# A change to a kernel

A Trainium2 kernel in Tile. Each change is traced through the code before it is run; then its result is given, and at the end why.

## The inputs

From the reference program:

~~~python
D_MODEL = 1024
BATCH = 1
SEQ = 256
DEPTH = 4
DEC_BATCH = 8
DEC_SEQ = 4
PAST_LEN = 2048
PAGE_SIZE = 128
N_MIXERS = 3
N_RET = (DEPTH + 2) // 3
N_SSD = (DEPTH + 1) // 3
N_GDN = DEPTH // 3
RET_HEADS = 4
RET_DK = D_MODEL // RET_HEADS
RET_DV = 2 * RET_DK
RET_QK = RET_HEADS * RET_DK
RET_V = RET_HEADS * RET_DV
RET_IN = 2 * RET_QK + 2 * RET_V
ROPE_BASE = 10000.0
SSD_INNER = 2 * D_MODEL
SSD_HEADDIM = 64
SSD_HEADS = SSD_INNER // SSD_HEADDIM
SSD_GROUPS = 8
SSD_STATE = 128
SSD_CONV_DIM = SSD_INNER + 2 * SSD_GROUPS * SSD_STATE
SSD_IN = SSD_INNER + SSD_CONV_DIM + SSD_HEADS
SSD_NORM_GROUP = SSD_INNER // SSD_GROUPS
GDN_KH = 8
GDN_VH = 16
GDN_DK = 128
GDN_DV = 128
GDN_KD = GDN_KH * GDN_DK
GDN_V = GDN_VH * GDN_DV
GDN_CONV_DIM = 2 * GDN_KD + GDN_V
GDN_IN = GDN_CONV_DIM + GDN_V + 2 * GDN_VH
CONV_W = 4
D_FF = 4 * D_MODEL
CHUNK = 64
RMS_EPS = 1e-6
kernel_name = "hybrid_retention_ssd_gdn_decoder_step"
~~~

The reference program's inputs, by name, type and shape:

~~~text
x_prompt: float32 [1, 256, 1024]
x_sample: float32 [8, 4, 1024]
state_ret: float32 [2, 8, 4, 256, 512]
state_ssd: float32 [1, 8, 32, 64, 128]
state_ssd_conv: float32 [1, 8, 3, 4096]
state_gdn: float32 [1, 8, 16, 128, 128]
state_gdn_conv: float32 [1, 8, 3, 4096]
norm_mix: float32 [4, 1024]
norm_mlp: float32 [4, 1024]
norm_final: float32 [1024]
ret_w_in: float32 [2, 1024, 6144]
ret_w_out: float32 [2, 2048, 1024]
ssd_w_in: float32 [1, 1024, 6176]
ssd_conv_w: float32 [1, 4, 4096]
ssd_conv_b: float32 [1, 4096]
ssd_dt_bias: float32 [1, 32]
ssd_a_log: float32 [1, 32]
ssd_d: float32 [1, 32]
ssd_norm: float32 [1, 2048]
ssd_w_out: float32 [1, 2048, 1024]
gdn_w_in: float32 [1, 1024, 6176]
gdn_conv_w: float32 [1, 4, 4096]
gdn_dt_bias: float32 [1, 16]
gdn_a_log: float32 [1, 16]
gdn_norm: float32 [1, 128]
gdn_w_out: float32 [1, 2048, 1024]
mlp_w_up: float32 [4, 1024, 4096]
mlp_w_down: float32 [4, 4096, 1024]
~~~

## The kernel

This version passes the check below. Parts that the changes do not touch are left out, as marked.

~~~python
import itertools
import numpy as np
from contextlib import ExitStack, nullcontext
import concourse.bass as bass
import concourse.tile as tile
from concourse import mybir
F32 = mybir.dt.float32
F32R = mybir.dt.float32r
I32 = mybir.dt.int32
AF = mybir.ActivationFunctionType
ALU = mybir.AluOpType
PSUM = bass.MemoryType.PSUM
D = 1024
SEQ = 256
DB, DS = 8, 4
NS = DB * DS
T = SEQ + NS
# ... lines 18 to 25 left out
RET_H, SSD_H, GDN_H = 4, 32, 16
# ... lines 27 to 29 left out
def make_consts():
# ... lines 31 to 65 left out
    sel = np.zeros((128, 2))
# ... lines 67 to 85 left out
    s4 = sj & (jx[:, None] == jx[None, :])
# ... lines 87 to 93 left out
    lms = [s4 & (jt[:, None] // (2 * n) == jt[None, :] // (2 * n)) & ((jt // n % 2)[:, None] == 1) & ((jt // n % 2)[None, :] == 0)
# ... lines 95 to 98 left out
    u1 = np.zeros((128, 2, 128), f)
# ... lines 100 to 104 left out
def run(gen):
    for _ in gen:
        pass
class K:
    def __init__(self, ctx, tc, I, O, C, layers):
        self.tc, self.nc, self.I, self.O, self.C = tc, tc.nc, I, O, C
# ... lines 111 to 114 left out
        E = ctx.enter_context
        self.const = E(tc.tile_pool(name="const", bufs=1))
        self.xp = E(tc.tile_pool(name="xp", bufs=1))
        self.raw = E(tc.tile_pool(name="raw", bufs=2))
        self.wsp = E(tc.tile_pool(name="wsp", bufs=4))
        self.actp = E(tc.tile_pool(name="actp", bufs=1))
        self.tmp = E(tc.tile_pool(name="tmp", bufs=3))
        self.psd = E(tc.tile_pool(name="psd", bufs=3, space=PSUM))
        self.psm = E(tc.tile_pool(name="psm", bufs=5, space=PSUM))
        def cload(name, shape=None, src=None):
            a = I[name] if src is None else src
            t = self.const.tile(list(a.shape) if shape is None else shape, F32, name="c_" + name)
            nc.sync.dma_start(t, a)
            return t
# ... lines 129 to 136 left out
        nc, I = self.nc, self.I
# ... lines 138 to 144 left out
        ps = self.ps("pv")
# ... lines 146 to 152 left out
    def ps(self, name, tag="m"):
        return self.psm.tile([128, 512], F32, name=name, tag=tag, bufs=2 if tag == "s" else 3)
# ... lines 155 to 158 left out
    def dense(self, xh, xl, w, evac, pre=None):
        nc, tc = self.nc, self.tc
        n, kt = w.shape[1], len(xh)
        cw = 2048 // kt
        sw = 1024 // kt
        for c0 in range(0, n, cw):
            cn = min(cw, n - c0)
            if pre is None:
                raw = self.raw.tile([128, kt, cn], F32, name="raw", tag="raw")
                with self.tc.high_priority(HP):
                    step = cn if self.started or c0 else sw
                    for s0 in range(0, cn, step):
                        nc.sync.dma_start(raw[:, :, s0:s0 + step],
                                          w[:, c0 + s0:c0 + s0 + step].rearrange("(k p) n -> p k n", p=128))
            else:
                raw = pre
            for s0 in range(0, cn, sw):
                sn = min(sw, cn - s0)
                hs, ls = [], []
                for kh in range(0, kt, kt // 2):
                    wh = self.wsp.tile([128, kt // 2, sn], F32R, name="wh", tag="wh")
                    wl = self.wsp.tile([128, kt // 2, sn], F32R, name="wl", tag="wl")
                    src = raw[:, kh:kh + kt // 2, s0:s0 + sn]
                    with self.tc.high_priority(HP):
                        nc.scalar.copy(wh, src)
                        first = self.hold.pop(0) if self.hold else None
                        with tc.issue_after(first.ins) if first else nullcontext():
                            nc.vector.tensor_tensor(out=wl, in0=src, in1=wh, op=ALU.subtract)
                    hs += [wh[:, k] for k in range(kt // 2)]
                    ls += [wl[:, k] for k in range(kt // 2)]
                for o in range(0, sn, 128):
                    os = slice(o, min(o + 128, sn))
                    self.ahead -= 1
                    if 0 <= self.ahead < 2:
                        ps = self.ps("psd", "s")[:, 0:T]
                    else:
                        ps = self.psd.tile([128, T], F32, name="psd", tag="d")
                    po = ps[:os.stop - o]
                    for k in range(kt):
                        nc.tensor.matmul(po, lhsT=hs[k][:, os], rhs=xh[k], start=(k == 0), stop=False)
                        nc.tensor.matmul(po, lhsT=hs[k][:, os], rhs=xl[k], start=False, stop=False)
                        self.last_mm = nc.tensor.matmul(po, lhsT=ls[k][:, os], rhs=xh[k], start=False,
                                                        stop=(k == kt - 1))
                    evac((c0 + s0 + o) // 128, ps)
                    yield kt * 3 * 0.124
# ... lines 204 to 223 left out
    def split(self, src, hi, lo):
        nc = self.nc
        nc.scalar.copy(hi, src)
        nc.vector.tensor_tensor(out=lo, in0=src, in1=hi, op=ALU.subtract)
    def rsqrt(self, ms, rows=slice(0, 128)):
        n = ms.shape[1]
        y = self.tmp.tile([128, 10], F32, name="rs_y", tag="rs_y", bufs=4)[:, 0:n]
        self.nc.gpsimd.tensor_tensor(out=y[rows], in0=ms[rows], in1=self.mhalf[rows].broadcast_to([rows.stop - rows.start, n]),
                                     op=ALU.pow)
        return y
    def norm_apply(self, rb):
        nc, nx = self.nc, self.nx
        for k in range(KT):
# ... lines 237 to 239 left out
            h = self.xp.tile([128, T], F32R, name=f"xh{k}", tag=f"xh{k}")
            l = self.xp.tile([128, T], F32R, name=f"xl{k}", tag=f"xl{k}")
            nc.scalar.activation(h, t, AF.Copy, scale=g)
# ... lines 243 to 247 left out
    def norm_add(self, k):
# ... lines 249 to 252 left out
        if k == KT - 1:
            sq = self.tf288("sq")
            nc.scalar.activation(sq, x, AF.Square)
            nc.vector.tensor_tensor(out=acc, in0=acc, in1=sq, op=ALU.add)
        if nx["g0"] < 64:
            h = self.xp.tile([128, T], F32R, name=f"xh{k}", tag=f"xh{k}")
            l = self.xp.tile([128, T], F32R, name=f"xl{k}", tag=f"xl{k}")
            nc.scalar.activation(h, x, AF.Copy, scale=g)
# ... lines 261 to 263 left out
        else:
            h = self.xp.tile([128, T], F32, name=f"xg{k}", tag=f"xh{k}")
            l = None
            if k < KT - 1:
                nc.scalar.activation(h, x, AF.Copy, scale=g)
            else:
                nc.vector.tensor_scalar(out=h, in0=x, scalar1=g, scalar2=None, op0=ALU.mult)
        nx["h"].append(h)
        nx["l"].append(l)
# ... lines 273 to 275 left out
        elif k < KT - 1:
            sq = self.tf288("sq")
            nc.scalar.activation(sq, x, AF.Square)
            nc.gpsimd.tensor_tensor(out=acc, in0=acc, in1=sq, op=ALU.add)
    def tok_rstd(self, acc, n, eps=EPS):
        nc = self.nc
        m = 3 * len(acc)
        ps = self.ps("ps_st", "s")
# ... lines 284 to 288 left out
        nc.vector.tensor_scalar(out=ms, in0=ps[:, 0:m], scalar1=1.0 / n, scalar2=eps, op0=ALU.mult, op1=ALU.add)
        return self.rsqrt(ms)
    def bcast(self, r, c):
        nc = self.nc
        ps = self.ps("ps_bc", "s")
        for g, (lo, hi) in enumerate(((0, 128), (128, 256), (256, 288))):
            rhs = self.ident if g < 2 else self.ident[:, 96:128]
            nc.tensor.matmul(ps[:, lo:hi], lhsT=r[:, 3 * c + g:3 * c + g + 1].broadcast_to([128, 128]), rhs=rhs,
                             start=True, stop=True)
        return ps
    def norm_finish(self):
        nc = self.nc
        r = self.tok_rstd([self.nx["acc"]], D)
        ps = self.bcast(r, 0)
        rb = self.xp.tile([128, T], F32, name="rb", tag="rb", bufs=2)
        nc.scalar.copy(rb, ps[:, 0:T])
        return rb
    def mixer(self, li):
        kind, j, i = self.layers[li]
        ctx = ExitStack()
        gen = (self.retention, self.ssd, self.gdn)[kind](ctx, j, i)
        next(gen)
        return ctx, gen
# ... lines 312 to 317 stand in the diff
            with tc.high_priority(1000):
                for h in range(2):
                    hs = slice(h * D // 2, (h + 1) * D // 2)
                    nc.sync.dma_start(xt[:, :, hs], I["x_prompt"][0].rearrange("(a p) d -> p a d", p=128)[:, :, hs])
                v = self.t128("norm_tok")[:32]
# ... lines 323 to 325 left out
                ps = self.ps("pv")
# ... lines 327 to 329 left out
            for k in range(KT):
                ps = self.ps("ps_x")
                ks = slice(k * 128, (k + 1) * 128)
# ... lines 333 to 339 left out
        next(cur[1])
        next(cur[1])
        for li in range(len(self.layers)):
            ctx, gen = cur
            run(gen)
# ... lines 345 to 350 left out
            with tc.tile_pool(name=f"mlp{i}", bufs=2) as mp:
                self.mlp(mp, i, 64 if last else self.layers[li + 1][2] * 8, None if last else cur[1])
        r = self.tok_rstd([self.nx["acc"]], D)
        with tc.tile_pool(name="fin", bufs=1) as fp:
# ... lines 355 to 357 left out
            for hlf in range(2):
                hs = slice(hlf * 512, (hlf + 1) * 512)
                for g, (lo, n) in enumerate(((0, 128), (128, 128), (256, 32))):
# ... lines 361 to 371 left out
                    else:
                        nc.scalar.activation(y[:n, g, hs], ps[:n, 0:512], AF.Copy, scale=sc[:n])
                nc.sync.dma_start(O["y_prompt"][0].rearrange("(a p) d -> p a d", p=128)[:, :, hs], y[:, 0:2, hs])
            for t in range(DS):
                nc.scalar.dma_start(O["y_sample"][:, t, :], y[t * DB:(t + 1) * DB, 2])
    def act_tiles(self):
        h = [self.actp.tile([128, T], F32R, name=f"ah{k}", tag=f"ah{k}") for k in range(KT)]
        l = [self.actp.tile([128, T], F32R, name=f"al{k}", tag=f"al{k}") for k in range(KT)]
        return h, l
    def add_out(self, k, ps):
        self.nc.vector.tensor_tensor(out=self.x[k], in0=self.x[k], in1=ps, op=ALU.add)
    def mlp(self, mp, i, nxt, consts):
        nc, I = self.nc, self.I
# ... lines 385 to 390 stand in the diff
                v = mp.tile([128, T], F32, name="v", tag="v")
                a = mp.tile([128, T], F32, name="a", tag="a")
                nc.scalar.activation(v, ps, AF.Relu)
# ... lines 394 to 400 stand in the diff
                nc.vector.tensor_tensor(out=rb2, in0=rb, in1=rb, op=ALU.mult)
            if q in (0, 2) and consts:
                next(consts)
            if q == 3:
                self.norm_start(nxt)
            def down(o, ps):
                t = self.t288("dn")
                nc.vector.tensor_tensor(out=t, in0=ps, in1=rb2, op=ALU.mult)
                e = nc.vector if q == 3 and o >= KT - 2 else nc.gpsimd
# ... lines 410 to 416 stand in the diff
    def w_out(self, w, m, act, i):
        if m == 3:
            self.norm_start(32 + i * 8)
        def ev(o, ps):
            self.add_out(o, ps)
            if m == 3:
                self.norm_add(o)
        yield from self.dense(act[0], act[1], w[m * 512:(m + 1) * 512, :], ev)
    def units(self, proj, chain, gate, fin, w, i, side=None):
# ... lines 426 to 436 left out
        run(proj(0))
# ... lines 438 to 445 left out
        run(out(3))
    def silu_gate(self, pool, ps, rb, tag):
# ... lines 448 to 455 left out
        nc.scalar.activation(th, gh, AF.Tanh, scale=0.5)
        nc.vector.scalar_tensor_tensor(out=sg, in0=th, scalar=1.0, in1=gh, op0=ALU.add, op1=ALU.mult)
        return sg
    def retention(self, ctx, j, i):
        nc, tc, I, O, C = self.nc, self.tc, self.I, self.O, self.C
        E = ctx.enter_context
# ... lines 462 to 471 left out
        nc.scalar.copy(rsum, istk)
        yield
        yield
        rp = E(tc.tile_pool(name=f"ret{i}", bufs=1))
        xh, xl = self.nx["h"], self.nx["l"]
        rb = cr = sr = None
        units = {}
        def proj(h):
# ... lines 480 to 482 left out
            for which, dst in ((0, q), (1, kk)):
                def ev(o, ps):
# ... lines 485 to 493 left out
                    else:
# ... lines 495 to 498 left out
                        nc.gpsimd.tensor_tensor(out=dst[:, 1], in0=dst[:, 1], in1=b, op=ALU.add)
                yield from self.dense(xh, xl, w[:, which * 1024 + h * 256:which * 1024 + (h + 1) * 256], ev)
# ... lines 501 to 511 left out
        def scan(h):
# ... lines 513 to 537 left out
            vst = rp.tile([128, 512], F32R, name="vst", tag="vst")
# ... lines 539 to 556 left out
            kst = rp.tile([128, 256], F32, name="kst", tag="kst")
# ... lines 558 to 603 left out
            for bp in range(4):
                S = rp.tile([128, 2, 2, 512], F32, name="S", tag="S", bufs=2)
# ... lines 606 to 612 left out
                for b in range(2):
# ... lines 614 to 616 left out
                    for z in range(2):
                        up = self.ps("ps_up")
# ... lines 619 to 655 left out
    def conv_setup(self, pool, w, buf):
# ... lines 657 to 659 left out
        with self.tc.tile_pool(name="bt", bufs=2) as bp:
# ... lines 661 to 750 left out
        V = nc.vector
        V.scalar_tensor_tensor(out=a, in0=x, scalar=-1.0, in1=x, op0=ALU.mult, op1=ALU.max)
        nc.scalar.activation(u, a, AF.Exp, scale=-1.0)
        V.tensor_scalar(out=a, in0=u, scalar1=2.0, scalar2=None, op0=ALU.add)
        V.reciprocal(a, a)
        V.tensor_tensor(out=s, in0=u, in1=a, op=ALU.mult)
        V.tensor_tensor(out=s2, in0=s, in1=s, op=ALU.mult)
        V.tensor_scalar(out=p, in0=s2, scalar1=1.0 / 17, scalar2=None, op0=ALU.mult)
        for k in (15, 13, 11, 9, 7, 5, 3):
            V.scalar_tensor_tensor(out=p, in0=p, scalar=1.0 / k, in1=s2, op0=ALU.add, op1=ALU.mult)
        V.scalar_tensor_tensor(out=p, in0=p, scalar=1.0, in1=s, op0=ALU.add, op1=ALU.mult)
        V.tensor_scalar(out=r, in0=x, scalar1=0.0, scalar2=None, op0=ALU.max)
        V.scalar_tensor_tensor(out=r, in0=p, scalar=2.0, in1=r, op0=ALU.mult, op1=ALU.add)
# ... lines 764 to 787 left out
    def ssd(self, ctx, j, i):
        nc, tc, I, O, C = self.nc, self.tc, self.I, self.O, self.C
        E = ctx.enter_context
        cp = E(tc.tile_pool(name=f"ssdc{i}", bufs=1))
        w = I["ssd_w_in"][j]
        V, A, G, PE = nc.vector, nc.scalar, nc.gpsimd, nc.tensor
        def cload(name):
            a = I[name]
            t = cp.tile(list(a.shape), F32, name="c_" + name)
            nc.sync.dma_start(t, a)
            return t
        tri, trs, tris, trss, istk, gmask = (cload(n) for n in
# ... lines 800 to 812 left out
        V.tensor_scalar(out=nea, in0=nea, scalar1=-1.0, scalar2=None, op0=ALU.mult)
        V.tensor_scalar(out=bias, in0=self.vec[:, 72:104], scalar1=0.5, scalar2=None, op0=ALU.mult)
        cw, cb = yield from self.conv_setup(cp, I["ssd_conv_w"][j], I["state_ssd_conv"][j])
        yield
        rp = E(tc.tile_pool(name=f"ssd{i}", bufs=1))
        xh, xl = self.nx["h"], self.nx["l"]
# ... lines 819 to 823 left out
        def bc3(ap, n):
            return ap.unsqueeze(2).broadcast_to([ap.shape[0], ap.shape[1], n])
        def bcm(ap, n):
            return ap.unsqueeze(1).broadcast_to([ap.shape[0], n, ap.shape[1]])
        tok = self.gates_tok(rp, xh, xl, w[:, 6144:6176], wg, rb)
        V.tensor_tensor(out=tok, in0=tok, in1=bcm(dtb, 3), op=ALU.add)
# ... lines 830 to 837 left out
        V.tensor_tensor(out=lab, in0=bc3(la2[0:32, 2, 0:32], DB), in1=bcm(self.maskb[0:32], 32), op=ALU.mult)
        ps = self.ps("ps_ct")
        def mm(o, l, r, start=True, stop=True):
            PE.matmul(o, lhsT=l, rhs=r, start=start, stop=stop)
# ... lines 842 to 863 left out
        ps = self.ps("ps_cT")
# ... lines 865 to 870 left out
        V.scalar_tensor_tensor(out=cts, in0=cth, scalar=self.sel[:64, 0:1], in1=ps[:64, 0:T], op0=ALU.mult, op1=ALU.add)
# ... lines 872 to 881 left out
        def scan(m):
# ... lines 883 to 940 left out
            for g in range(2):
# ... lines 942 to 945 left out
                S = [rp.tile([128, DB, 128], F32, name="S", tag="S", bufs=3) for q in range(2)]
# ... lines 947 to 960 left out
                for q in range(2):
                    for bh in range(2):
                        up = self.ps("ps_up")
                        mm(up, xwt[:, (2 * g + q) * 128:(2 * g + q + 1) * 128],
                           bm[:, 4 * bh:4 * bh + 4].rearrange("p b n -> p (b n)"))
                        if bh == 0:
                            for b in range(4):
                                A.activation(S[q][:, 4 * bh + b], S[q][:, 4 * bh + b], AF.Copy,
                                             scale=dec[:, 4 * m + 2 * g + q, 4 * bh + b:4 * bh + b + 1])
                            s4 = S[q][:, 4 * bh:4 * bh + 4].rearrange("p b n -> p (b n)")
# ... lines 971 to 980 left out
            for g in range(2):
                gs = slice(64 * g, 64 * g + 64)
                V.tensor_tensor(out=yis[gs].rearrange("p (h d) -> p h d", d=64),
                                in0=yi[gs, 0:256].rearrange("p (h d) -> p h d", d=64),
                                in1=bc3(ect[gs, 8 * m + 4 * g:8 * m + 4 * g + 4], 64), op=ALU.mult)
            yv = []
            for pr in range(4):
                g = pr // 2
                y = self.ps("ps_y")
                Ps = []
                for r in range(2):
                    hl = 2 * pr + r
                    h = 8 * m + hl
                    bc = self.ps("ps_cbc", "s")
                    mm(bc[:, 0:T], e2[:, h:h + 1].broadcast_to([64, 128]), cts)
                    Et = rp.tile([128, 416], F32, name="Et", tag="Et", bufs=3)
                    for (o, n, src, gi) in ((160, 128, 0, 0), (0, 128, 128, 1), (128, 32, 256, 2)):
                        A.activation(Et[:, o:o + n], bc[:, src:src + n], AF.Relu, scale=-1.0, bias=ct[:, gi, h:h + 1])
                    A.activation(Et[:, 288:416], bc[:, 128:256], AF.Exp, bias=rc0[:, h:h + 1])
                    A.activation(Et[:, 0:288], Et[:, 0:288], AF.Exp, scale=-1.0)
# ... lines 1001 to 1003 left out
                    cs = slice(64 * hl, 64 * hl + 64)
# ... lines 1005 to 1007 left out
                    Ps.append(P)
                mm(y[:, 256:288], yis[64 * g:64 * g + 64, (pr % 2) * 128:(pr % 2 + 1) * 128], istk[64 * g:64 * g + 64],
                   True, False)
                for r in range(2):
                    hl = 2 * pr + r
                    mm(y[64 * r:64 * r + 64, 256:288], xds[0:32, 64 * hl:64 * hl + 64], Ps[r][0:32, 128:160], False, True)
                t = rp.tile([128, T], F32, name="yv", tag=f"yv{pr}")
                V.scalar_tensor_tensor(out=t, in0=xs[pr], scalar=dsk[:, 4 * m + pr:4 * m + pr + 1], in1=y[:, 0:T],
                                       op0=ALU.mult, op1=ALU.add)
                yv.append(t)
            ps = self.ps("ps_ps")
            for pr in range(4):
                for tt in range(2):
                    mm(ps[:, pr * 128:(pr + 1) * 128], xw[:, tt, pr * 128:(pr + 1) * 128], btok[:, tt, pr // 2],
                       tt == 0, tt == 1)
            pst = rp.tile([128, 4, 128], F32, name="pst", tag="k2", bufs=2)
            A.copy(pst.rearrange("p a b -> p (a b)"), ps)
            nc.sync.dma_start(O["p_ssd"][j, 0, hs].rearrange("(q r) p n -> (r p) q n", r=2), pst)
            u["y"] = yv
            yield YS[5]
        def gate(m):
            sgs = []
            def ev(o, ps):
                sgs.append(self.silu_gate(rp, ps, st["rb"], f"sg{o}"))
            yield from self.dense(xh, xl, w[:, m * 512:(m + 1) * 512], ev)
            units[m]["sg"] = sgs
        def fin(m, ah, al):
            u = units.pop(m)
            acc = []
            for a in range(4):
                y = u["y"][a]
                G.tensor_tensor(out=y, in0=y, in1=u["sg"][a], op=ALU.mult)
                if a % 2 == 0:
                    acc.append(rp.tile([128, T], F32, name="gacc", tag=f"gacc{a}"))
                    A.activation(acc[-1], y, AF.Square)
                else:
                    sq = self.tf288("gsq")
                    A.activation(sq, y, AF.Square)
                    V.tensor_tensor(out=acc[-1], in0=acc[-1], in1=sq, op=ALU.add)
# ... lines 1047 to 1049 left out
            for g in range(2):
                ps = self.bcast(r, g)
                for q in range(2):
# ... lines 1053 to 1057 left out
                    self.split(o, ah[a], al[a])
        self.units(proj, scan, gate, fin, I["ssd_w_out"][j], i)
    def gdn(self, ctx, j, i):
        nc, tc, I, O, C = self.nc, self.tc, self.I, self.O, self.C
        E = ctx.enter_context
        cp = E(tc.tile_pool(name=f"gdnc{i}", bufs=1))
        w = I["gdn_w_in"][j]
        V, A, G, PE = nc.vector, nc.scalar, nc.gpsimd, nc.tensor
        ident = self.ident
        def cload(name):
            a = I[name]
# ... lines 1069 to 1076 stand in the diff
        e2 = cp.tile([64, 16], F32R, name="e2")
        dtb = self.rowbc(cp, "dtb", I["gdn_dt_bias"][j], 16)
        nea = self.rowbc(cp, "nea", I["gdn_a_log"][j], 16)
        wg = self.gates_load(cp, w[:, 6144:6176])
        yield
        A.copy(e2, istk)
        A.activation(nea, nea, AF.Exp)
        V.tensor_scalar(out=nea, in0=nea, scalar1=-1.0, scalar2=None, op0=ALU.mult)
        cw, cb = yield from self.conv_setup(cp, I["gdn_conv_w"][j], I["state_gdn_conv"][j])
        yield
        rp = E(tc.tile_pool(name=f"gdn{i}", bufs=1))
        xh, xl = self.nx["h"], self.nx["l"]
        gk = rp.tile([128, DB, 128], F32, name="gk", tag="vm", bufs=2).rearrange("p a b -> p (a b)")
# ... lines 1090 to 1097 left out
        def bc3(ap, n):
            return ap.unsqueeze(2).broadcast_to([ap.shape[0], ap.shape[1], n])
        def bcm(ap, n):
            return ap.unsqueeze(1).broadcast_to([ap.shape[0], n, ap.shape[1]])
        def mm(o, l, r, start=True, stop=True):
            PE.matmul(o, lhsT=l, rhs=r, start=start, stop=stop)
        def small(name, *sh):
            return rp.tile([128] + list(sh), F32, name=name)
        tok = self.gates_tok(rp, xh, xl, w[:, 6144:6176], wg, rb)
        beta, g = small("beta", 3, 16), small("g", 3, 16)
        ax = self.t128("ax")[:, 0:48].rearrange("p (g h) -> p g h", g=3)
        A.activation(beta, tok[:, :, 0:16], AF.Tanh, scale=0.5)
        V.tensor_scalar(out=beta, in0=beta, scalar1=0.5, scalar2=0.5, op0=ALU.mult, op1=ALU.add)
        V.tensor_tensor(out=ax, in0=tok[:, :, 16:32], in1=bcm(dtb, 3), op=ALU.add)
        sp = self.softplus(rp, ax.rearrange("p g h -> p (g h)"), 48)
        V.tensor_tensor(out=g, in0=sp.rearrange("p (g h) -> p g h", g=3), in1=bcm(nea, 3), op=ALU.mult)
        gd = small("gd", 2, 2, 32)
# ... lines 1115 to 1117 left out
        g2, b2 = small("g2", 4), small("b2", 4)
        for q in range(4):
            qs = slice(32 * q, 32 * q + 32)
# ... lines 1121 to 1123 left out
        V.tensor_tensor(out=gb, in0=bcm(g[0:32, 2], DB), in1=bc3(self.maskb[0:32], 16), op=ALU.mult)
        ps = self.ps("ps_gc")
        for tt in range(2):
            mm(ps[:, 16 * tt:16 * tt + 16], tri, g[:, tt])
            mm(ps[:, 36 + 16 * tt:52 + 16 * tt], trs, g[:, tt])
        mm(ps[:, 32:36], t4i, g2)
# ... lines 1130 to 1141 stand in the diff
        V.scalar_tensor_tensor(out=nbe, in0=beta[:, 1], scalar=-1.0, in1=eg1, op0=ALU.mult, op1=ALU.mult)
        V.scalar_tensor_tensor(out=nbe2, in0=b2, scalar=-1.0, in1=eg2, op0=ALU.mult, op1=ALU.mult)
        ps = self.ps("ps_cT")
        for tt in range(2):
            mm(ps[:64, 128 * tt:128 * tt + 128], gd[:, tt].rearrange("p d h -> p (d h)"), tri)
        cth = rp.tile([64, 256], F32R, name="cth")
        cts = rp.tile([64, 256], F32R, name="cts")
        A.copy(cth, ps[:64, 0:256])
        V.scalar_tensor_tensor(out=cts, in0=cth, scalar=self.sel[:64, 0:1], in1=ps[:64, 0:256], op0=ALU.mult, op1=ALU.add)
        units = {}
        Ye = rp.tile([128, 8, 128], F32, name="Ye")
        G.memset(Ye, 0.0)
        T64 = rp.tile([64, 8, 64], F32, name="T64")
        G.memset(T64, 0.0)
        def proj(m):
# ... lines 1157 to 1159 left out
            for (c0, dst) in ((m * 256, [qk[:, 0], qk[:, 1]]), (1024 + m * 256, [qk[:, 2], qk[:, 3]]), (2048 + m * 512, v)):
                yield from self.conv_dense(rp, xh, xl, w[:, c0:c0 + len(dst) * 128], c0 // 128, rb, cw, cb, None, dst, tails, tl)
            units[m] = {"qk": qk, "v": v, "tails": tails}
        def kt(name, tag, bufs, shape=(128, 4, 128)):
# ... lines 1164 to 1166 left out
        def prep(m):
# ... lines 1168 to 1170 left out
            for kh in range(2):
                ps = self.ps("ps_dif", "s")
                h0 = 4 * m + 2 * kh
                for r in range(2):
                    mm(ps[:, r * 256:(r + 1) * 256], e2[:, h0 + r:h0 + r + 1].broadcast_to([64, 128]), cts)
                Et = rp.tile([128, 2, 2, 128], F32, name="Et", tag=f"Et{kh}")
                pv = ps.rearrange("p (r t y) -> p r t y", r=2, t=2)
                for r in range(2):
                    for tt in range(2):
                        A.activation(Et[:, r, tt], pv[:, r, tt], AF.Abs, bias=nct[:, tt, h0 + r:h0 + r + 1])
                er = rp.tile([128, 2, 128], F32, name="er", tag="er")
                A.activation(er, pv[:, :, 1], AF.Exp)
                e_ = Et.rearrange("p r t y -> p (r t y)")
                A.activation(e_, e_, AF.Exp, scale=-1.0)
                G.tensor_tensor(out=qd[:, 2 * kh:2 * kh + 2], in0=er, in1=bcm(qk[:, kh, 128:256], 2), op=ALU.mult)
                Es.append(Et)
            rb2 = rp.tile([128, 32], F32, name="rb2", tag="rb2")
            V.tensor_scalar(out=rb2, in0=i4, scalar1=g2[:, m:m + 1], scalar2=None, op0=ALU.mult)
            ps = self.ps("ps_dif2", "s")
            mm(ps[:, 0:32], b32, rb2)
            e1 = rp.tile([128, 32], F32, name="e1", tag="e1")
            V.tensor_scalar(out=e1, in0=ps[:, 0:32], scalar1=gc[:, 32 + m:33 + m], scalar2=None, op0=ALU.subtract)
            A.activation(e1, e1, AF.Abs)
            A.activation(e1, e1, AF.Exp, scale=-1.0)
            self.conv_state(rp, u["tails"], O["p_gdn_conv"][j], O["s_gdn_conv"][j], "on", 2)
            ssq = rp.tile([128, 10], F32, name="ssq", tag="ssq", bufs=2)
            kt_ = kt("ktok", "vn", 1)
            for z in range(2):
                ps = self.ps("ps_qk")
                for tt in range(2):
                    for a in range(2):
                        o = (2 * tt + a) * 128
                        PE.transpose(ps[:, o:o + 128], qk[:, 2 * z + a, tt * 128:(tt + 1) * 128], ident)
                sq = rp.tile([128, 4, 128], F32, name="sq", tag="sq")
                A.activation(flat(sq), ps, AF.Square)
                if z:
                    A.copy(flat(kt_), ps)
                V.reduce_sum(ssq[:, 4 * z:4 * z + 4], sq, axis=mybir.AxisListType.X)
            ps = self.ps("ps_qs")
            for a in range(2):
                for q in range(4):
                    mm(ps[32 * q:32 * q + 32, a * 128:(a + 1) * 128], qk[:, 2 * a + q // 2, SEQ:T], ident)
# ... lines 1213 to 1219 stand in the diff
            eq = rp.tile([128, 5], F32, name="eq", tag="eq", bufs=2)
            rk2 = rp.tile([128, 5], F32, name="rk2", tag="rk2")
            rk = self.rsqrt(ssq)
            G.tensor_scalar(out=eq[:, 0:4], in0=ssq[:, 0:4], scalar1=128.0 * EPS, scalar2=None, op0=ALU.mult)
            G.tensor_scalar(out=eq[:, 4:5], in0=ssq[:, 8:9], scalar1=128.0 * EPS, scalar2=None, op0=ALU.mult)
            gm = kt("gm", "gm", 1, (128, 2, 2, 256))
            for tt in range(2):
                ps = self.ps("ps_gram")
                ts = slice(tt * 128, tt * 128 + 128)
                for kh in range(2):
                    mm(ps[:, kh * 256:kh * 256 + 256], qk[:, 2 + kh, ts], qk[:, kh:4:2, ts])
                V.tensor_tensor(out=gm[:, tt], in0=ps.rearrange("p (h y) -> p h y", h=2), in1=bcm(gmask, 2), op=ALU.mult)
            ps2 = self.ps("ps_gram2")
            for q in range(4):
                cs = slice(32 * q, 32 * q + 32)
# ... lines 1235 to 1241 left out
            hs = slice(4 * m, 4 * m + 4)
            def two(ap):
                return ap.unsqueeze(len(ap.shape)).broadcast_to(list(ap.shape) + [2])
# ... lines 1245 to 1260 left out
            for b in range(4):
                bs = slice(32 * b, 32 * b + 32)
                A.copy(Lc[bs], L[bs, :, bs])
            for kh in range(2):
                for r in range(2):
                    G.tensor_tensor(out=Es[kh][:, r], in0=Es[kh][:, r], in1=gm[:, :, kh, 0:128], op=ALU.mult)
            Ls = rp.tile([128, 32, 32], F32, name="Ls", tag="vm", bufs=2)
            V.transpose(Ls, Lc.rearrange("p t y -> p y t").unsqueeze(2).broadcast_to([128, 32, 4, 8]))
            X = rp.tile([128, 32, 8], F32, name="X", tag="X")
            V.tensor_copy(X, xi0)
            for i_ in range(31):
                n, kk = 31 - i_, i_ // 4 + 1
                t = Lc.rearrange("p t y -> p (t y)")[:, 0:n * kk].rearrange("p (n k) -> p n k", k=kk)
                V.tensor_tensor(out=t, in0=bc3(Ls[:, i_, i_ + 1:32], kk), in1=bcm(X[:, i_, 0:kk], n), op=ALU.mult)
# ... lines 1275 to 1277 left out
            for b in range(4):
                bs = slice(32 * b, 32 * b + 32)
                V.transpose(Ye[bs, :, bs], Tm[bs])
            for b in range(2):
                bs = slice(32 * b, 32 * b + 32)
                G.tensor_copy(T64[bs, :, bs], Tm[bs])
            sm = rp.tile([128, 2, 32], F32, name="sm", tag="sm")
            V.tensor_tensor(out=sm[:, 0], in0=ps2[:, 0:32], in1=i4, op=ALU.mult)
            V.scalar_tensor_tensor(out=sm[:, 1], in0=ps2[:, 32:64], scalar=sc2[:, 0:1], in1=s4, op0=ALU.mult, op1=ALU.mult)
            V.tensor_tensor(out=sm, in0=sm, in1=bcm(e1, 2), op=ALU.mult)
            yield YG[2]
            kd, vbs = kt("kd", "gm", 1, (128, 2, 4, 128)), []
            for tt in range(2):
                G.tensor_tensor(out=kd[:, tt].rearrange("p (k r) y -> p k r y", r=2),
                                in0=kt_[:, 2 * tt:2 * tt + 2].unsqueeze(2).broadcast_to([128, 2, 2, 128]),
                                in1=ek[:, tt, hs].rearrange("p (k r) -> p k r", r=2).unsqueeze(3).broadcast_to([128, 2, 2, 128]),
                                op=ALU.mult)
                ps = self.ps("ps_v")
                for h in range(4):
                    PE.transpose(ps[:, h * 128:(h + 1) * 128], v[h][:, tt * 128:(tt + 1) * 128], ident)
                vb = kt("vb", "vb", 2)
                for h in range(4):
                    A.activation(vb[:, h], ps[:, h * 128:(h + 1) * 128], AF.Copy, scale=be1[:, tt, h:h + 1])
                vbs.append(vb)
# ... lines 1302 to 1305 left out
            A.activation(vb2, ps[:, 0:128], AF.Copy, scale=sc2[:, 1:2])
# ... lines 1307 to 1310 left out
            def expand(k, t):
                G.tensor_tensor(out=t.rearrange("p (c y) -> p c y", c=4), in0=bcm(sm[:, 1], 4),
                                in1=lms[:, k].rearrange("p (c y) -> p c y", c=4), op=ALU.mult)
            expand(0, t)
            V.tensor_tensor(out=Tm2, in0=ident, in1=t, op=ALU.subtract)
            PE.transpose(ps[:, 0:128], Tm2, ident)
            yield YG[4]
            Y2 = rp.tile([128, 128], F32, name="Y2", tag="Y2")
            A.copy(Y2, ps[:, 0:128])
# ... lines 1320 to 1323 left out
            A.copy(W2, ps[:, 128:256])
# ... lines 1325 to 1328 left out
            G.tensor_tensor(out=at2.rearrange("p (c y) -> p c y", c=4), in0=bcm(sm[:, 0], 4),
                            in1=b32.rearrange("p (c y) -> p c y", c=4), op=ALU.mult)
            u.update(Tm=Tm, L=L, at=Es, qd=qd, kd=kd, vb=vbs, ncf=ncf, eq=eq, sc2=sc2, Y2=Y2, x4=x4, vb2=vb2, at2=at2)
        def sample(m):
            u = units[m]
            while "x4" not in u:
                yield None
            qk, Y2, x4, vb2, at2, sc2, eq = (u[n] for n in ("qk", "Y2", "x4", "vb2", "at2", "sc2", "eq"))
            on2 = u["on2"] = rp.tile([128, 128], F32, name="on2", tag="on2")
            for pr in range(2):
# ... lines 1339 to 1349 stand in the diff
                kS = rp.tile([128, 2, 64], F32, name="kS", tag="kS", bufs=2)
                for a in range(2):
                    A.copy(kS[:, a].rearrange("p (h t b) -> p h b t", h=2, b=DB), pv[:, :, :, 4 * a:4 * a + 4])
                pu = self.ps("ps_u2", "s")
                for a in range(2):
                    mm(pu[hp, a * 128:(a + 1) * 128], kS[:, a], ident)
                qo, r2, o2 = (rp.tile([128, 128], F32, name=n_, tag=n_) for n_ in ("qo", "r2", "o2"))
                V.scalar_tensor_tensor(out=r2[hp], in0=pu[hp, 128:256], scalar=sc2[hp, 2:3], in1=vb2[hp], op0=ALU.mult,
                                       op1=ALU.add)
                A.activation(qo[hp], pu[hp, 0:128], AF.Copy, scale=eg2[hp, m:m + 1])
                yield 1.0
                pn = self.ps("ps_n2", "s")
# ... lines 1362 to 1398 stand in the diff
                V.scalar_tensor_tensor(out=ms[hp], in0=oo[hp], scalar=1.0 / 128, in1=eq[hp, 4:5], op0=ALU.mult, op1=ALU.add)
                r = self.rsqrt(ms, hp)
                A.activation(on2[hp], o2[hp], AF.Copy, scale=r[hp])
        def loop(m):
            u = units[m]
            hs = slice(4 * m, 4 * m + 4)
# ... lines 1405 to 1411 left out
            for c in range(2):
                lo = slice(64 * c, 64 * c + 32)
# ... lines 1414 to 1416 left out
            for t in range(8):
                for c in range(2):
                    lo = slice(64 * c, 64 * c + 32)
                    mm(ps[lo, 32 * t:32 * t + 32], Tm[lo, t], W[lo, t])
            for c in range(2):
                lo = slice(64 * c, 64 * c + 32)
                A.copy(Ye[lo, :, 64 * c + 32:64 * c + 64], ps[lo, 0:256].rearrange("p (t y) -> p t y", t=8))
# ... lines 1424 to 1434 left out
            A.copy(Ye[0:64, :, 64:128], ps[0:64].rearrange("p (t y) -> p t y", t=8))
            yield YG[9]
            on = []
            def solve(tt, r):
# ... lines 1439 to 1442 left out
                A.copy(flat(vn), ps)
# ... lines 1444 to 1449 left out
            def output(tt, vn, S):
                po = self.ps("ps_o")
                for h in range(4):
                    h_ = slice(h * 128, (h + 1) * 128)
# ... lines 1454 to 1461 left out
                V.scalar_tensor_tensor(out=ms.rearrange("p (k r) -> p k r", r=2), in0=oo.rearrange("p (k r) -> p k r", r=2),
                                       scalar=1.0 / 128, in1=bc3(eq[:, 2 * tt:2 * tt + 2], 2), op0=ALU.mult, op1=ALU.add)
                r = self.rsqrt(ms)
                t = kt("on", "on", 2)
                for h in range(4):
                    A.activation(t[:, h], po[:, h * 128:(h + 1) * 128], AF.Copy, scale=r[:, h:h + 1])
                on.append(t)
# ... lines 1469 to 1472 left out
            A.copy(flat(S1), ps)
            Sd = kt("Sd", "Sd", 1)
            G.tensor_tensor(out=Sd, in0=S1, in1=bc3(cd[:, hs], 128), op=ALU.mult)
# ... lines 1476 to 1481 left out
            for h in range(4):
                V.scalar_tensor_tensor(out=r1[:, h], in0=ps[:, h * 128:(h + 1) * 128], scalar=ncf[:, h:h + 1], in1=r1[:, h],
                                       op0=ALU.mult, op1=ALU.add)
# ... lines 1485 to 1488 left out
            V.tensor_tensor(out=flat(Sd), in0=flat(Sd), in1=ps, op=ALU.add)
            nc.sync.dma_start(O["p_gdn"][j, 0, hs].rearrange("h k v -> k h v"), Sd)
# ... lines 1491 to 1493 left out
        def gate(m):
            sgs = []
            def ev(o, ps):
                sgs.append(self.silu_gate(rp, ps, st["rb"], f"sg{o}"))
            yield from self.dense(xh, xl, w[:, 4096 + m * 512:4096 + (m + 1) * 512], ev)
            units[m]["sg"] = sgs
        def fin(m, ah, al):
            u = units.pop(m)
            on = u["on"] + [u["on2"]]
            for h in range(4):
                hp = slice(32 * h, 32 * h + 32)
                ps = self.ps("ps_oT")
                PE.transpose(ps[:, 0:128], on[0][:, h], ident)
                PE.transpose(ps[:, 128:256], on[1][:, h], ident)
                PE.transpose(ps[:, 256:288], on[2][hp], ident[hp, hp])
                o = self.tf288("o")
                V.scalar_tensor_tensor(out=o, in0=ps[:, 0:T], scalar=self.vec[:, 120:121], in1=u["sg"][h],
                                       op0=ALU.mult, op1=ALU.mult)
                self.split(o, ah[h], al[h])
            yield 0.0
        def scan(m):
# ... lines 1515 to 1520 stand in the diff
    ("p_gdn", (1, 1, 16, 128, 128)), ("p_gdn_conv", (1, 1, 3, CONV_D)),
    ("s_ret", (2, DB, 4, 256, 512)), ("s_ssd", (1, DB, 32, 64, 128)), ("s_ssd_conv", (1, DB, 3, CONV_D)),
    ("s_gdn", (1, DB, 16, 128, 128)), ("s_gdn_conv", (1, DB, 3, CONV_D)),
]
def trunk(tc, I, O, C, layers):
    with ExitStack() as ctx:
        K(ctx, tc, I, O, C, layers).run()
def kernel(**inputs):
    import concourse.bacc as bacc
    from concourse.bass_utils import run_bass_kernel_spmd
    C = make_consts()
# ... lines 1532 to 1534 left out
    I = {n: nc.dram_tensor(n, a.shape, mybir.dt.from_np(a.dtype), kind="ExternalInput").ap()
         for n, a in arrays.items()}
    O = {n: nc.dram_tensor(n, s, F32, kind="ExternalOutput").ap() for n, s in OUTS}
    layers = [(kind, j, i) for i, (kind, j) in enumerate(LAYERS)]
    with tile.TileContext(nc) as tc:
        trunk(tc, I, O, C, layers)
    r = run_bass_kernel_spmd(nc, [arrays], core_ids=[0])
    return tuple(r.results[0][n] for n, _ in OUTS)
~~~

## The check

Each version is built for the chip and then run in the instruction-level simulator with its race detector on. The run must end, and the outputs must be finite and agree with the reference within bounds. A version can fail by a data race, a semaphore race, a deadlock, NaN or inf, wrong values, a read of memory that it has not written, or a refusal by the build. The simulator fills memory that was never written with NaN and refuses most reads of bytes that still belong to an earlier tile. Tile gives a tile its slot at its first write; tiles of one tag take their slots in the order in which the code first writes them, while other ready work may be reordered; a deadlock over slots is found when the kernel is built.

## Change 1, to the kernel above

~~~diff
--- before.py
+++ after.py
@@ -312,6 +312,9 @@
     def run(self):
         nc, tc, I, O = self.nc, self.tc, self.I, self.O
         self.x = [self.xp.tile([128, T], F32, name=f"x{k}", tag=f"x{k}") for k in range(KT)]
+        self.late = {"x4": self.xp.tile([128, 4, 2, 128], F32, name="x4", tag="x4"),
+                     "cd": self.xp.tile([128, 128], F32, name="cd", tag="cd")}
+        self.later = None
         with tc.tile_pool(name="inp", bufs=1) as ip:
             xt = ip.tile([128, 2, D], F32, name="xt")
             xs = ip.tile([NS, D], F32, name="xs")
@@ -385,6 +388,11 @@
         xh, xl = self.nx["h"], self.nx["l"]
         acc0 = self.nx
         rb2 = None
+        late = self.later(mp) if self.later else iter(())
+        self.later = None
+        def blocks(gen):
+            for _ in gen:
+                next(late, None)
         for q in range(4):
             ah, al = self.act_tiles()
             def up(o, ps):
@@ -394,7 +402,7 @@
                 nc.gpsimd.tensor_tensor(out=a, in0=v, in1=v, op=ALU.mult)
                 nc.scalar.activation(ah[o], v, AF.Square)
                 nc.vector.tensor_tensor(out=al[o], in0=a, in1=ah[o], op=ALU.subtract)
-            run(self.dense(xh, xl, I["mlp_w_up"][i, :, q * 1024:(q + 1) * 1024], up))
+            blocks(self.dense(xh, xl, I["mlp_w_up"][i, :, q * 1024:(q + 1) * 1024], up))
             if q == 0:
                 rb = self.norm_finish()
                 rb2 = mp.tile([128, T], F32, name="rb2", bufs=1)
@@ -410,7 +418,8 @@
                 e.tensor_tensor(out=self.x[o], in0=self.x[o], in1=t, op=ALU.add)
                 if q == 3:
                     self.norm_add(o)
-            run(self.dense(ah, al, I["mlp_w_down"][i, q * 1024:(q + 1) * 1024, :], down))
+            blocks(self.dense(ah, al, I["mlp_w_down"][i, q * 1024:(q + 1) * 1024, :], down))
+        run(late)
     def act_quarter(self, m):
         return [[self.actp.tile([128, T], F32R, name=f"a{p}{k}", tag=f"a{p}{4 * (m % 2) + k}") for k in range(4)]
                 for p in "hl"]
@@ -1069,8 +1078,7 @@
             t = cp.tile(list(a.shape), F32, name="c_" + name)
             nc.sync.dma_start(t, a)
             return t
-        b32, lms, gmask, m4, xi0, u1 = (cload(n) for n in (
-            "gdn_b32", "gdn_lms", "gdn_gm", "gdn_m4", "gdn_x0", "gdn_u1"))
+        b32, lms, gmask, m4, xi0 = (cload(n) for n in ("gdn_b32", "gdn_lms", "gdn_gm", "gdn_m4", "gdn_x0"))
         i4, s4 = m4[:, 0], m4[:, 1]
         istk = cp.tile([64, 16], F32, name="istk")
         nc.sync.dma_start(istk, I["ssd_istk"][0:64, 0:16])
@@ -1130,12 +1138,13 @@
         mm(ps[:, 68:72], t4s, g2)
         mm(ps[:, 72:88], self.ones, g[:, 1])
         mm(ps[:, 88:216], self.ones[0:32], gb.rearrange("p b h -> p (b h)"))
-        gc, ge = small("gc", 36), small("ge", 216)
+        gc, ge = small("gc", 36), small("ge", 88)
         A.copy(gc, ps[:, 0:36])
-        A.activation(ge, ps[:, 0:216], AF.Exp)
+        A.activation(ge, ps[:, 0:88], AF.Exp)
+        late = self.late
+        A.activation(late["cd"], ps[:, 88:216], AF.Exp)
         eg1, eg2, ek, ek2 = ge[:, 16:32], ge[:, 32:36], ge[:, 36:68].rearrange("p (t h) -> p t h", t=2), ge[:, 68:72]
         cd = ge[:, 72:88]
-        cd2 = ge[:, 88:216].rearrange("p (b h) -> p b h", b=DB)
         nct = small("nct", 2, 16)
         V.tensor_scalar(out=nct.rearrange("p t h -> p (t h)"), in0=gc[:, 0:32], scalar1=-1.0, scalar2=None, op0=ALU.mult)
         nbe, nbe2 = small("nbe", 16), small("nbe2", 4)
@@ -1213,7 +1222,7 @@
             sq = rp.tile([128, 4, 128], F32, name="sq", tag="sq")
             A.activation(flat(sq)[:, 0:256], ps[:, 0:256], AF.Square)
             V.reduce_sum(ssq[:, 8:10], sq[:, 0:2], axis=mybir.AxisListType.X)
-            x4 = rp.tile([128, 2, 128], F32, name="x4", tag="x4")
+            x4 = late["x4"][:, m]
             A.activation(x4[:, 0], ps[:, 128:256], AF.Copy, scale=ek2[:, m:m + 1])
             yield YG[0]
             V.tensor_scalar(out=ssq, in0=ssq, scalar1=EPS, scalar2=None, op0=ALU.add)
@@ -1339,11 +1348,9 @@
                 hp = slice(64 * pr, 64 * pr + 64)
                 pT = self.ps("ps_kS", "s")
                 pv = pT[:, 0:128].rearrange("p (h b c) -> p h b c", h=2, b=DB)
-                Sts = []
                 for h in range(2):
                     St = rp.tile([128, DB, 128], F32, name="St", tag="St", bufs=3)
                     nc.sync.dma_start(St, I["state_gdn"][j, :, 4 * m + 2 * pr + h].rearrange("b k v -> k b v"))
-                    Sts.append(St)
                     for b in range(DB):
                         mm(pv[:, h, b], St[:, b], qk[:, pr:4:2, SEQ + b:T:DB])
                     yield 1.8
@@ -1362,37 +1369,10 @@
                 mm(pn[hp, 0:128], Y2[hp, hp], r2[hp])
                 A.copy(x4[hp, 1], pn[hp, 0:128])
                 yield 1.0
-                ps = self.ps("ps_x4", "s")
-                for h in range(2):
-                    mm(ps[:, 256 * h:256 * h + 256], u1[hp, h], x4[hp].rearrange("p a k -> p (a k)"))
-                pv = ps.rearrange("p (h a k) -> p h a k", h=2, a=2)
-                xh4 = rp.tile([128, 2, 2, 128], F32R, name="xh4", tag="xh4")
-                kst = rp.tile([128, 2, 128], F32R, name="kst", tag="kst")
-                vst = rp.tile([128, 2, 128], F32, name="vst", tag="vst")
-                A.copy(xh4.rearrange("p h a k -> p (h a k)"), ps)
-                V.scalar_tensor_tensor(out=vst, in0=xh4[:, :, 1], scalar=self.sel[:, 0:1], in1=pv[:, :, 1],
-                                       op0=ALU.mult, op1=ALU.add)
-                V.scalar_tensor_tensor(out=kst, in0=xh4[:, :, 0], scalar=self.sel[:, 1:2], in1=pv[:, :, 0],
-                                       op0=ALU.mult, op1=ALU.add)
                 po = self.ps("ps_o2", "s")
                 mm(po[hp, 0:128], at2[hp, hp], x4[hp, 1])
                 V.tensor_tensor(out=o2[hp], in0=qo[hp], in1=po[hp, 0:128], op=ALU.add)
                 yield 1.0
-                for h in range(2):
-                    hl = 2 * pr + h
-                    vm = rp.tile([128, DB, 128], F32R, name="vm", tag="vm", bufs=2)
-                    G.tensor_tensor(out=vm, in0=bcm(vst[:, h], DB), in1=bc3(self.maskb, 128), op=ALU.mult)
-                    St = Sts[h]
-                    for bh in range(2):
-                        up = self.ps("ps_up", "s")
-                        mm(up, kst[:, h], vm[:, 4 * bh:4 * bh + 4].rearrange("p b n -> p (b n)"))
-                        for b in range(4):
-                            bb = 4 * bh + b
-                            A.activation(St[:, bb], St[:, bb], AF.Copy, scale=cd2[:, bb, 4 * m + hl:4 * m + hl + 1])
-                        s4_ = St[:, 4 * bh:4 * bh + 4].rearrange("p b n -> p (b n)")
-                        V.tensor_tensor(out=s4_, in0=s4_, in1=up, op=ALU.add)
-                    nc.sync.dma_start(O["s_gdn"][j, :, 4 * m + hl].rearrange("b k v -> k b v"), St)
-                    yield 0.5
                 oo = rp.tile([128, 1], F32, name="oo1", tag="oo1", bufs=2)
                 A.activation(qo[hp], o2[hp], AF.Square, accum_out=oo[hp])
                 ms = rp.tile([128, 1], F32, name="ms1", tag="ms1", bufs=2)
@@ -1515,6 +1495,56 @@
             yield from prep(m)
             yield from loop(m)
         self.units(proj, scan, gate, fin, I["gdn_w_out"][j], i, sample)
+        self.later = lambda pool: self.gdn_states(pool, j)
+    def gdn_states(self, pool, j):
+        nc, I, O = self.nc, self.I, self.O
+        V, A, G, PE = nc.vector, nc.scalar, nc.gpsimd, nc.tensor
+        x4, cd = self.late["x4"], self.late["cd"].rearrange("p (b h) -> p b h", b=DB)
+        u1 = pool.tile([128, 2, 128], F32, name="u1", bufs=1)
+        nc.sync.dma_start(u1, I["gdn_u1"])
+        Sts = []
+        def load(hd):
+            St = pool.tile([128, DB, 128], F32, name="St", tag="St", bufs=4)
+            nc.sync.dma_start(St, I["state_gdn"][j, :, hd].rearrange("b k v -> k b v"))
+            Sts.append(St)
+        load(0)
+        load(1)
+        yield
+        for hd in range(GDN_H):
+            m, pr, h = hd // 4, hd % 4 // 2, hd % 2
+            if hd + 2 < GDN_H:
+                load(hd + 2)
+            if h == 0:
+                hp = slice(64 * pr, 64 * pr + 64)
+                ps = self.ps("ps_x4", "s")
+                for q in range(2):
+                    PE.matmul(ps[:, 256 * q:256 * q + 256], lhsT=u1[hp, q], rhs=x4[hp, m].rearrange("p a k -> p (a k)"),
+                              start=True, stop=True)
+                pv = ps.rearrange("p (h a k) -> p h a k", h=2, a=2)
+                xh4 = pool.tile([128, 2, 2, 128], F32R, name="xh4", tag="xh4")
+                kst = pool.tile([128, 2, 128], F32R, name="kst", tag="kst")
+                vst = pool.tile([128, 2, 128], F32, name="vst", tag="vst")
+                A.copy(xh4.rearrange("p h a k -> p (h a k)"), ps)
+                V.scalar_tensor_tensor(out=vst, in0=xh4[:, :, 1], scalar=self.sel[:, 0:1], in1=pv[:, :, 1],
+                                       op0=ALU.mult, op1=ALU.add)
+                V.scalar_tensor_tensor(out=kst, in0=xh4[:, :, 0], scalar=self.sel[:, 1:2], in1=pv[:, :, 0],
+                                       op0=ALU.mult, op1=ALU.add)
+                yield
+            vm = pool.tile([128, DB, 128], F32R, name="vm", tag="vm")
+            G.tensor_tensor(out=vm, in0=vst[:, h].unsqueeze(1).broadcast_to([128, DB, 128]),
+                            in1=self.maskb.unsqueeze(2).broadcast_to([128, DB, 128]), op=ALU.mult)
+            St = Sts[hd]
+            for b in range(DB):
+                A.activation(St[:, b], St[:, b], AF.Copy, scale=cd[:, b, hd:hd + 1])
+            yield
+            for bh in range(2):
+                up = self.ps("ps_up", "s")
+                PE.matmul(up, lhsT=kst[:, h], rhs=vm[:, 4 * bh:4 * bh + 4].rearrange("p b n -> p (b n)"), start=True,
+                          stop=True)
+                s4 = St[:, 4 * bh:4 * bh + 4].rearrange("p b n -> p (b n)")
+                V.tensor_tensor(out=s4, in0=s4, in1=up, op=ALU.add)
+            nc.sync.dma_start(O["s_gdn"][j, :, hd].rearrange("b k v -> k b v"), St)
+            yield
 OUTS = [
     ("y_prompt", (1, SEQ, D)), ("y_sample", (DB, DS, D)),
     ("p_ret", (2, 1, 4, 256, 512)), ("p_ssd", (1, 1, 32, 64, 128)), ("p_ssd_conv", (1, 1, 3, CONV_D)),
~~~

### Trace

**1. Hunks.**
- `run`: adds `self.late`, with `x4` [128,4,2,128] and `cd` [128,128] in pool `xp`, each its own tag; sets `self.later = None`.
- `mlp`: takes a generator from `self.later(mp)`, advances it once per dense block through `blocks`, and drains it by `run(late)`.
- `gdn` constants: `u1` is no longer loaded.
- Gates: `ge` shrinks from 216 to 88 columns; the exponentials of `ps[:, 88:216]` go to `late["cd"]`; `cd2` goes.
- `prep`: `x4` becomes `late["x4"][:, m]`.
- `sample`: the list `Sts`, the x4 expansion, the state update, the stores to `s_gdn` and two yields per pair go.
- `gdn_states`: new; holds those operations, with tags `u1`, `St` (4), `xh4`, `kst`, `vst`, `vm` (2 each) in the mlp pool, and PSUM tag `s`.

**2. Is `self.later` set at the right moment?** `run()` sets it to None before any mlp. `gdn` ends with `self.units(...)`, whose visible body uses `run(proj(0))` and `run(out(3))` and so returns when its work is emitted; then the lambda is stored. `run(gen)` in the layer loop exhausts the gdn generator before `self.mlp(mp, i, ...)`. With DEPTH 4 the kinds are retention, ssd, gdn, retention (N_GDN = 1), so the mlp of layer 2 consumes it. In the other mlps `late` is `iter(())`, for which `next(late, None)` returns None and `run` does nothing. The generator is drained before the `with tc.tile_pool(name=f"mlp{i}")` block exits, so no tile outlives its pool.

**3. Who writes `x4` before it is read?** For each m from 0 to 3, `prep` writes `x4[:, 0]` on 128 partitions from `ps[:, 128:256]`. `sample` writes `x4[hp, 1]` for hp = 0:64 and 64:128. Together they cover all 2·128 columns of slice m. `sample` still waits on `while "x4" not in u`, and `u.update(... x4=x4 ...)` still supplies it. The slice of the late tile has the old tile's shape [128,2,128], so `x4[hp, 1]` in the matmul with `at2` indexes the same way. Slice m stays untouched by m+1, and tag `x4` in `xp` has no second tile, so the bytes survive until the mlp. All four slices are complete provided `sample(3)` is drained inside `units`; those lines are left out, but `fin` reads `u["on2"]`, whose rows `sample` writes last, after `x4[hp, 1]` in the code.

**4. Do `ge` and `cd` keep their contents?** The largest printed index into `ge` is now `cd = ge[:, 72:88]`, which ends exactly at 88. `late["cd"]` receives 128 columns, laid out "(b h)" by the matmul with `gb.rearrange("p b h -> p (b h)")`, eight by sixteen. `gdn_states` views it as "p (b h) -> p b h" and takes `cd[:, b, hd:hd + 1]`. Before, the index was 4m+hl with hl = 2pr+h. For hd = 13: m = 3, pr = 0, h = 1, giving 12+1 = 13. For hd = 0 and hd = 15 it agrees too (15: m = 3, pr = 1, h = 1). The printed lines hold no other reader of `cd2` or of the old `u1`.

**5. Does the state ring run out?** Before the first yield heads 0 and 1 are loaded. At hd = 0 head 2 is loaded, at hd = 1 head 3: four slots full. At hd = 2 head 4 needs head 0's slot; head 0's last access is its store, emitted at the end of trip 0, earlier in the code. At hd = 13 the load is head 15, taking head 11's slot, already stored. At 14 and 15 no load is issued. The store reads `St` on the same queue that later refills the slot; the Trainium skill's DMA page says two DMAs through one engine are not ordered. Tile generates a completion wait from the release of the tile, which depends on all accessors. That closes the refill.

**6. The other rings.** `xh4`, `kst`, `vst` are written at h = 0 and used for both heads of the pair; pair 1's tiles take the second slots and pair 2 reuses pair 0's, whose readers are all earlier. `vm` alternates over two slots, each consumed by the two matmuls of its own trip. `u1` has one slot and is written once. None of the new tags matches `v`, `a` or `rb2`.

**7. Can PSUM tag `s` lock up?** It has two banks. `ps_x4` is written by two matmuls and consumed by `A.copy` and two VectorE operations before the next yield; each `up` is written and added within one segment. No `s` tile is held open over a yield by the new code. The dense generator yields after `evac`, so its own bank, if it is an `s` tile, already has its consumer emitted. `norm_finish` allocates `ps_st` and `ps_bc` in one stretch between two `blocks` calls. Each successor in the ring therefore waits only on readers of earlier code, and no cycle appears. The left-out `ahead` and `hold` settings are not visible.

**8. Operands.** `u1[hp, q]` and `x4[hp, m]` both start at partition 0 or 64, and both are F32; the outputs are columns 0:256 and 256:512 of one bank, each with `start=True, stop=True`. The second start clears accumulate bits over the bank, as the PSUM page warns, but the first group is already finished and its data stays. `kst` and `vm` are both F32R; `up` is 512 fp32, exactly one bank. GpSimd's multiply reads `vst` and `maskb`, both SBUF. The VectorE operations take one PSUM input each (`pv`, `up`) with an SBUF partner, all starting at partition 0.

**9. Counts of yields.** `gdn_states` yields once, then 2·16 + 8 = 40 times: 41. The mlp gives 4·(8+8) = 64 blocks, so the generator finishes before `run(late)`, which would handle any remainder. In `sample` fewer yields remain; the visible consumers take its values as pacing only, and `units` is left out.

**10. Values and DRAM.** Each head is loaded from `state_gdn`, which nothing writes, scaled by `cd`, added to `up` over batches 0–3 and 4–7, and stored once to its own `s_gdn[j, :, hd]`. `sample` used its own `St` unscaled for its k and q products, and still does, with no in-place scaling left there. The results are those of the removed lines.

**11. Space.** The mlp pool gains 1 + 16 + 4 + 2 + 2 + 8 = 33 KiB per partition. The gdn pools, closed by then if the left-out lines close `ctx`, held `St` 12, `vm` 8, `Ye` 4, `gm`/`kd` 4 and many 2 KiB tiles, which exceeds 33 KiB. `xp` grows 4.5 KiB for the whole run, while gdn drops `u1` 1, `x4` 1, `xh4` 2, `kst` 1, `vst` 1 and half a KiB of `ge`. The ssd and retention phases only grow; their totals cannot be formed from the printed lines.

**12. Weighing.** No fault was found in lifetime, indexing, ordering or operands. The riskiest new access is the late read of `x4[hp, m]` in the mlp after gdn's pools are gone; it is closed by `self.late`'s place in `xp`, one tag and one tile. The remaining doubt is the 4.5 KiB added under ssd and retention, and unseen scheduling in `units`. The forecast is that the version should pass.

Verdict before the run: it passes the check (chance of passing: 83 in 100).

### Result

The version deadlocked.

~~~text
DeadlockException: Deadlock detected!
Tile x4_94 (needed by I-14483, InstActivation from kernel.py::1226) is waiting for a slot of tag 'x4' (without tag= or offset=, a tile's tag is its name) of pool 'xp' (bufs=1); all of that tag's slots are held by x4_90.
Tile rb2_16709 (needed by I-16710, InstTensorScalarPtr from kernel.py::1197) is waiting for a slot of tag 'rb2' (without tag= or offset=, a tile's tag is its name) of pool 'gdn2' (bufs=1); all of that tag's slots are held by rb2_15488.
Tile St_16237 (needed by I-16238, InstDMACopy from kernel.py::1353) is waiting for a slot of tag 'St' (without tag= or offset=, a tile's tag is its name) of pool 'gdn2' (bufs=3); all of that tag's slots are held by St_15333, St_15389, St_16137.
Tile sg_15593 (needed by I-15595, InstTensorScalarPtr from kernel.py::466) is waiting for a slot of tag 'sg0' of pool 'gdn2' (bufs=1); all of that tag's slots are held by sg_14520.
Tile sg_15630 (needed by I-15632, InstTensorScalarPtr from kernel.py::466) is waiting for a slot of tag 'sg1' of pool 'gdn2' (bufs=1); all of that tag's slots are held by sg_14557.
Tile raw_16189 (needed by I-16190, InstDMACopy from kernel.py::171) is waiting for a slot of tag 'raw' (without tag= or offset=, a tile's tag is its name) of pool 'raw' (bufs=2); all of that tag's slots are held by raw_15838, raw_16010.
Tile wh_15919 (needed by I-15921, InstTensorCopy from kernel.py::183) is waiting for a slot of tag 'wh' (without tag= or offset=, a tile's tag is its name) of pool 'wsp' (bufs=4); all of that tag's slots are held by wh_15801, wh_15805, wh_15840, wh_15844.
Tile psd_15809 (needed by I-15810, InstMatmult from kernel.py::198) is waiting for a slot of tag 'd' of pool 'psd' (bufs=3); all of that tag's slots are held by psd_15567, psd_15604, psd_15664.
Tile sg_15690 (needed by I-15692, InstTensorScalarPtr from kernel.py::466) is waiting for a slot of tag 'sg2' of pool 'gdn2' (bufs=1); all of that tag's slots are held by sg_14617.
[cut]
~~~

## Trying a fix

The message's first line says that `x4_94`, needed by an activation at line 1226, waits for the one slot of tag `x4` in pool `xp`, held by `x4_90`. Change 1 creates `x4_94` in `self.late`. The line above it, `self.xp.tile([128, T], F32, name=f"x{k}", tag=f"x{k}")`, uses the same tag at k = 4, so `x4_90` is residual block `self.x[4]`. Trace steps 3 and 6 miss this. `self.x[4]` is written from the input and still updated by `add_out` and `down` after gdn. Those later updates need gdn's output, which needs `prep`'s write of `x4[:, 0]`: a cycle. The waits shown for `rb2`, `St`, `sg`, `raw`, `wh` and `psd` are likely its backlog; the list is cut. The late tile needs its own tag in `xp`, which must outlive gdn. Tag `cd` meets no printed namesake.

~~~diff
--- before.py
+++ after.py
@@ -313,5 +313,5 @@
         nc, tc, I, O = self.nc, self.tc, self.I, self.O
         self.x = [self.xp.tile([128, T], F32, name=f"x{k}", tag=f"x{k}") for k in range(KT)]
-        self.late = {"x4": self.xp.tile([128, 4, 2, 128], F32, name="x4", tag="x4"),
+        self.late = {"x4": self.xp.tile([128, 4, 2, 128], F32, name="late_x4", tag="late_x4"),
                      "cd": self.xp.tile([128, 128], F32, name="cd", tag="cd")}
         self.later = None
~~~

With tag `late_x4`, the tile has a slot that no residual block holds, so `prep` can write it and the cycle is gone. The shared slot was sized for the larger tile, 4096 bytes; separate slots add the residual tile's 1152 bytes per partition, giving the full 4.5 KiB of growth in `xp`. Space under the ssd and retention pools, and a scheduling fault hidden behind this deadlock, remain the risks; neither shows in the printed lines. Chance of passing: 85 in 100.

The patched version passed the check.

The run confirms that the shared tag caused the deadlock: with only that name and tag changed, the check passes, though the patched version was not run on a chip. It does not show how each other listed wait hung on that one, only that none of them stops the build any more. The output of `gdn` reads `x4[hp, 1]`, not `x4[:, 0]`; but the write of `x4[hp, 1]` needs the tile's slot too, which `self.x[4]` holds. The value of `KT` and the first write of the residual blocks stand in lines left out; the message's `x4_90` in pool `xp`, and the slices of 128 columns taken over `range(KT)` with `D = 1024`, bear out that `k` reaches 4. The patch cures the fault for the check. It adds no order and keeps the whole change, at the price of a separate slot.

## Why change 1 failed

Within a pool, tiles of one tag share its `bufs` slots, whatever Python object holds them: this is Tile's rule, and the message applies it. Before the change, `x4` was a tile of gdn's own pool `rp`, where no residual block lives, so the same tag was harmless. The move into `xp` took that separation away.

On a chip. The build stops while the instructions are being ordered, so no program exists and nothing reaches a chip.

The trace in hindsight. Step 3 went wrong: "tag `x4` in `xp` has no second tile". The line just above the new tile, `tag=f"x{k}"` over `range(KT)`, was never expanded. Writing out its tags would have shown "x4" a second time in a pool with `bufs=1`.

Step 1's "each its own tag" was already false for `x4`. Step 6 compared the new tags with `v`, `a` and `rb2`, which are in the mlp pool, and left `xp` out. Step 7's finding that no cycle appears covered PSUM tag `s` alone. Step 12 then rested the forecast on "one tag and one tile".

Step 11's 4.5 KiB does not fit the failing version. A shared slot takes the larger tile, so `x4` grows by 4096 − 1152 = 2944 bytes, and with `cd` at 512 the total is 3456 bytes. For the patched version 4.5 KiB is right, and it fits.

To carry over. When a tile is added to a pool or moved into one, compare its tag with every tag of that pool: expand f-string tags over their loops, and count a tile without `tag=` or `offset=` under its name. A match deadlocks if every slot of the tag is held by a tile that cannot be released before the new tile is written, because its later accesses depend on the new one. Otherwise the new tile may only have to wait for a slot.
